# A change to a kernel

A Trainium2 kernel in Tile. Each change is traced through the code before it is run; then its result is given, and at the end why.

## The inputs

From the reference program:

~~~python
D_MODEL = 1024
BATCH = 1
SEQ = 512
DEPTH = 1
DEC_BATCH = 1
DEC_SEQ = 64
PAST_LEN = 128
CHUNK = 64
Q_BLOCK = 128
EPS = 1e-6
NEG = -1e30
D_MLSTM = D_MODEL
H_M = 4
DH_M = D_MLSTM // H_M
CONV_W = 4
H_A = 8
NOPE = 128
ROPE = 64
V_DIM = 128
Q_LORA = 384
KV_LORA = 256
D_ATT = H_A * V_DIM
ROPE_THETA = 10000.0
ATT_SCALE = (NOPE + ROPE) ** -0.5
SPLITS = (D_MLSTM, D_MLSTM, H_M, H_M, D_MLSTM, D_MLSTM, Q_LORA, KV_LORA, ROPE, D_ATT, D_MODEL, D_MODEL)
N_IN = D_MLSTM * 4 + H_M * 2 + Q_LORA + KV_LORA + ROPE + D_ATT + D_MODEL * 2
kernel_name = "mlstm_mla_gated_hybrid_stream_step"
_drawn_inputs = setup_inputs
def setup_inputs(seed: int = 0) -> dict:
    key = jax.random.key(seed)
    ks = jax.random.split(key, 32)
    f32 = jnp.float32
    def nrm(k, shape, scale):
        return jax.random.normal(k, shape, f32) * scale
    def gain(k, shape):
        return 1.0 + 0.02 * jax.random.normal(k, shape, f32)
    b_i = nrm(ks[0], (DEPTH, H_M), 0.1)
    b_f = jnp.linspace(3.0, 6.0, H_M, dtype=f32)[None, :] + nrm(ks[1], (DEPTH, H_M), 0.1)
    return {
        "x_prompt": nrm(ks[2], (BATCH, SEQ, D_MODEL), 1.0),
        "x_sample": nrm(ks[3], (DEC_BATCH, DEC_SEQ, D_MODEL), 1.0),
        "cache_ckv": nrm(ks[4], (DEPTH, DEC_BATCH, PAST_LEN, KV_LORA), 1.0),
        "cache_kr": nrm(ks[5], (DEPTH, DEC_BATCH, PAST_LEN, ROPE), 1.0),
        "state_conv": nrm(ks[6], (DEPTH, DEC_BATCH, CONV_W - 1, D_MLSTM), 1.0),
        "state_C": nrm(ks[7], (DEPTH, DEC_BATCH, H_M, DH_M, DH_M), 0.5),
        "state_n": nrm(ks[8], (DEPTH, DEC_BATCH, H_M, DH_M), 0.5),
        "state_m": nrm(ks[9], (DEPTH, DEC_BATCH, H_M), 1.0),
        "norm_g": gain(ks[10], (DEPTH, D_MODEL)),
        "w_in": nrm(ks[11], (DEPTH, D_MODEL, N_IN), D_MODEL ** -0.5),
        "b_if": jnp.concatenate([b_i, b_f], axis=-1),
        "conv_w": nrm(ks[12], (DEPTH, CONV_W, D_MLSTM), CONV_W ** -0.5),
        "conv_b": nrm(ks[13], (DEPTH, D_MLSTM), 0.02),
        "wq_m": nrm(ks[14], (DEPTH, H_M, DH_M, DH_M), DH_M ** -0.5),
        "wk_m": nrm(ks[15], (DEPTH, H_M, DH_M, DH_M), DH_M ** -0.5),
        "hnorm_g": gain(ks[16], (DEPTH, H_M, DH_M)),
        "qn_g": gain(ks[17], (DEPTH, Q_LORA)),
        "w_uq": nrm(ks[18], (DEPTH, Q_LORA, H_A * (NOPE + ROPE)), Q_LORA ** -0.5),
        "kvn_g": gain(ks[19], (DEPTH, KV_LORA)),
        "w_ukv": nrm(ks[20], (DEPTH, KV_LORA, H_A * (NOPE + V_DIM)), KV_LORA ** -0.5),
        "g_qn": gain(ks[21], (DEPTH, NOPE)),
        "g_qr": gain(ks[22], (DEPTH, ROPE)),
        "g_kn": gain(ks[23], (DEPTH, NOPE)),
        "g_kr": gain(ks[24], (DEPTH, ROPE)),
        "w_pm": nrm(ks[25], (DEPTH, D_MLSTM, D_MODEL), D_MLSTM ** -0.5),
        "w_pa": nrm(ks[26], (DEPTH, D_ATT, D_MODEL), D_ATT ** -0.5),
        "w_out": nrm(ks[27], (DEPTH, D_MODEL, D_MODEL), D_MODEL ** -0.5),
    }
def setup_inputs(seed=0):
    import zlib
    import numpy as np
    out = dict(_drawn_inputs(seed))
    spreads = {}
    factors = {'cache_kr': 3.616,
     'hnorm_g': 8.0,
     'qn_g': 8.0,
     'kvn_g': 2.88,
     'g_qn': 8.0,
     'g_qr': 8.0,
     'g_kn': 8.0}
    for name, (base, spread) in spreads.items():
        noise = np.random.default_rng([zlib.crc32(name.encode()), seed]).standard_normal(out[name].shape)
        drawn = base * np.exp(spread * noise) if base else spread * noise
        out[name] = __import__('jax').numpy.asarray(drawn.astype(out[name].dtype))
    for name, factor in factors.items():
        out[name] = (out[name] * factor).astype(out[name].dtype)
    return out
~~~

## The kernel

This version passes the check below. Parts that the changes do not touch are left out, as marked.

~~~python
from contextlib import ExitStack
import concourse.bass as bass
from concourse import mybir
from concourse._compat import with_exitstack
F32 = mybir.dt.float32
F32R = mybir.dt.float32r
BF16 = mybir.dt.bfloat16
AF = mybir.ActivationFunctionType
ALU = mybir.AluOpType
AX = mybir.AxisListType
P = 128
D = 1024
SEQ, DEC, PAST = 512, 64, 128
T = SEQ + DEC
TK = SEQ + PAST + DEC
TP = SEQ + P
H_M, DH = 4, 256
H_A, NOPE, ROPE, VD = 8, 128, 64, 128
QL, KL = 384, 256
QH = NOPE + ROPE
KB = D // P
EPS = 1e-6
NEG = -1e30
SCALE = float(QH) ** -0.5
HT = T // 2
START = "X0 A Q X1 C0 X2 B C1 S X3 X4 T0 L T1 T3 C3 C2 C4 T2 R T4 J"
PLAN = "G0 K0 Z0 H0 Z1 K1 H1 G2 G1 Z2 P0 H2 Z3 Z4 H3 G3 K2 P1 H4 G4 Z5 Z6 H5 G5 K3 Z7 P2 H6 H7 G6 G7 P3"
O_X, O_V, O_I, O_O, O_Z = 0, 1024, 2048, 2056, 3080
O_CQ, O_KV, O_ZA, O_GM, O_GA = 4104, 4488, 4808, 5832, 6856
TILES = [(0, 128), (128, 128), (256, 128), (384, 128), (512, 64)]
KTILES = [(0, 128), (128, 128), (256, 128), (384, 128), (512, 128), (640, 64)]
@with_exitstack
def layer(ctx: ExitStack, tc, A, O):
    nc = tc.nc
    act, dve, pool, pe, sp = nc.scalar, nc.vector, nc.gpsimd, nc.tensor, nc.sync
    PSUM = bass.MemoryType.PSUM
    def mkpool(es, name, bufs=1, **kw):
        return es.enter_context(tc.tile_pool(name=name, bufs=bufs, reuse_waits="tile", **kw))
# ... lines 39 to 47 left out
    def MM():
        return [pmm.tile([P, 512], F32, tag="mm", name="mm")[:, 0:HT] for _ in range(2)]
    def SA():
        return psa.tile([P, 512], F32, tag="sa", name="sa")
    def SK():
        return psk.tile([P, 512], F32, tag="sk", name="sk")
    HALVES = (slice(0, HT), slice(HT, T))
    ident = const.tile([P, P], F32, name="ident")
    sp.dma_start(ident, A["ident"])
    mhalf = const.tile([P, 8], F32, name="mhalf")
    dve.memset(mhalf, -0.5)
    def rsqrt_of(dst, ms, n):
        pool.tensor_tensor(dst, ms, mhalf[0:n, 0:dst.shape[-1]], op=ALU.pow)
    cols = const.tile([P, 82], F32, name="cols")
    gqn_c = const.tile([P, 1], F32, name="gqn_c")
    gkn_c = cols[:, 81:82]
    def load_cols(wp):
        rows = wp.tile([82, P], F32, name="rows")
        sp.dma_start(rows[0:24], A["state_conv"].rearrange("j (b p) -> (j b) p", p=P))
        sp.dma_start(rows[24:32], A["hnorm_g"].rearrange("h (e p) -> (h e) p", p=P))
        sp.dma_start(rows[32:64], A["conv_w"].rearrange("j (b p) -> (j b) p", p=P))
        sp.dma_start(rows[64:72], A["conv_b"].rearrange("o (b p) -> (o b) p", p=P))
        sp.dma_start(rows[72:80], A["state_n"].rearrange("h (e p) -> (h e) p", p=P))
        sp.dma_start(rows[80:81], A["g_qn"])
        sp.dma_start(rows[81:82], A["g_kn"])
        cps = SK()
        pe.transpose(cps[:, 0:82], rows, ident[0:82, 0:82])
        dve.tensor_copy(cols, cps[:, 0:82])
        dve.tensor_scalar(gqn_c, cols[:, 80:81], SCALE, None, ALU.mult)
    hhi = hpool.tile([P, KB, T], F32R, name="hhi")
    hlo = hpool.tile([P, KB, T], F32R, name="hlo")
    def split_of(hi, lo, src, eng=None):
        act.copy(hi, src)
        (eng or dve).tensor_tensor(lo, src, hi.bitcast(F32), op=ALU.subtract)
    def wload(srcs, nk, n, wp=None, unit=1024):
        wp = wp or wts
        shp = lambda t: t[:, 0:nk * n].rearrange("p (k c) -> p k c", k=nk)
        raw = shp(wts.tile([P, 6 * QH], F32, tag="raw", name="raw", bufs=2))
        o = 0
        for s in srcs:
            sp.dma_start(raw[:, o:o + s.shape[0] // P], s.rearrange("(k p) c -> p k c", p=P))
            o += s.shape[0] // P
        hi = shp(wp.tile([P, unit], F32R, tag="whi", name="whi", bufs=2))
        lo = shp(wp.tile([P, unit], F32R, tag="wlo", name="wlo", bufs=2))
        split_of(hi, lo, raw)
        return hi, lo
    def gemm_f(ps, w, x, nk, c0=0, k0=0):
        whi, wlo = w
        xhi, xlo = x
        trip = [(a, b, k) for a, b in ((whi, xhi), (whi, xlo), (wlo, xhi)) for k in range(nk)]
        for j, sl in enumerate(HALVES):
            for n, (a, b, k) in enumerate(trip):
                pe.matmul(ps[j], a[:, k0 + k, c0:c0 + P], b[:, k, sl], start=(n == 0), stop=(n == len(trip) - 1))
    def both(hs, ks):
        for i, x in enumerate((hhi, hlo)):
            pool.tensor_copy(hs[:, ks, i * DEC:(i + 1) * DEC], x[:, ks, SEQ:T].bitcast(F32))
    def gemm_s(out, ws, x, t0):
        trip = [(a[:, k], k0 + k) for k0, w in ws for a in w for k in range(a.shape[1])]
        for i, (a, k) in enumerate(trip):
            pe.matmul(out, x[:, k, t0:t0 + P], a, start=(i == 0), stop=(i == len(trip) - 1))
    def gemm_t(out, w, x, nk, t0, L, c0, n):
        whi, wlo = w
        xhi, xlo = x
        trip = [(a, b, k) for a, b in ((whi, xhi), (whi, xlo), (wlo, xhi)) for k in range(nk)]
        for i, (a, b, k) in enumerate(trip):
            pe.matmul(out, b[:, k, t0:t0 + L], a[:, k, c0:c0 + n],
                      start=(i == 0), stop=(i == len(trip) - 1))
    def fold(dst, ps):
        dve.tensor_copy(dst, ps[DEC:P])
        dve.tensor_tensor(dst, dst, ps[0:DEC], op=ALU.add)
    def fblock(wd, col, x):
        w = wload([wd[:, col:col + P]], KB, P)
        ps = MM()
        gemm_f(ps, w, x, KB)
        return ps
    hx = (hhi, hlo)
    acol = gp.tile([P, 5, 4], F32, name="acol")
    wst = gp.tile([P, 5, 4], F32, name="wst")
    emc = gp.tile([P, 5, 4], F32, name="emc")
    decB = gp.tile([P, 5, 4], F32, name="decB")
    gT = gp.tile([P, 2, 5, 4], F32, name="gT")
    dve.memset(gT[64:P, 0, 4], NEG)
    dve.memset(gT[64:P, 1, 4], 100.0)
    gscr = drm.tile([2, 20, P], F32, name="gscr")
    gmscr = drm.tile([KB, P, T], F32, name="gmscr")
    part = pp.tile([P, KB, T], F32, name="part")
    def gm_block(f, tg):
        z = fblock(A["w_in"], O_GM + f * P, hx)
        for j, sl in enumerate(HALVES):
            act.activation(tg[:, sl], z[j], AF.Tanh, scale=0.5)
        sp.dma_start(gmscr[f], tg)
    mla_es = ctx.enter_context(ExitStack())
    mp = mkpool(mla_es, "mla", side="right")
    cqhi = mp.tile([P, 3, T + DEC], F32R, name="cqhi")
    cqlo = mp.tile([P, 3, SEQ], F32R, name="cqlo")
    ckhi = mp.tile([P, 2, TK + DEC], F32R, name="ckhi")
    cklo = mp.tile([P, 2, TK - DEC], F32R, name="cklo")
    krhi = mp.tile([P, TK], F32R, name="krhi")
    krlo = mp.tile([P, TK], F32R, name="krlo")
    cgq = mp.tile([P, 5, ROPE], F32, name="cgq")
    sgq = mp.tile([P, 5, ROPE], F32, name="sgq")
    with ExitStack() as es:
        s0 = mkpool(es, "start0", side="right")
        s1 = mkpool(es, "start", side="right")
        sw = mkpool(es, "startw", side="right")
        s2 = mkpool(es, "start2", side="right")
        nB = s0.tile([P, D], F32, tag="nB", name="nB", bufs=1)
        ones = s0.tile([P, P], F32, name="ones")
        dve.memset(ones, 1.0)
        small = {}
        for name, n in (("qn_g", QL), ("kvn_g", KL), ("g_kr", ROPE), ("g_qr", ROPE), ("b_if", 8)):
            small[name] = s0.tile([P, n], F32, name=name + "_b")
        wrm = s2.tile([P, P], BF16, name="wrm")
        dve.memset(wrm, 0.0)
        wps = SK()
        for _ in range(60):
            pe.matmul(wps[:, 0:P], wrm, wrm, start=True, stop=True)
        cos2 = s2.tile([P, 5, ROPE], F32, name="cos2")
        sin2 = s2.tile([P, 5, ROPE], F32, name="sin2")
        cgk = s2.tile([P, 5, ROPE], F32, name="cgk")
        sgk = s2.tile([P, 5, ROPE], F32, name="sgk")
        gq = s2.tile([P, ROPE], F32, name="gq")
        def load_small():
            for name in list(small)[1:]:
                sp.dma_start(small[name], A[name].rearrange("o d -> (o d)").partition_broadcast(P))
            for tb, src in ((cos2, A["cos2"]), (sin2, A["sin2"])):
                sp.dma_start(tb, src)
            pool.tensor_scalar(gq, small["g_qr"], SCALE, None, ALU.mult)
            for cg, sg, g in ((cgk, sgk, small["g_kr"]), (cgq, sgq, gq)):
                pool.tensor_tensor(cg, cos2, g.unsqueeze(1).broadcast_to([P, 5, ROPE]), op=ALU.mult)
                for a, b in ((0, 32), (32, 0)):
                    pool.tensor_tensor(sg[:, :, a:a + 32], sin2[:, :, a:a + 32],
                                       g[:, b:b + 32].unsqueeze(1).broadcast_to([P, 5, 32]), op=ALU.mult)
        NKV = KL + ROPE
        wB = [sw.tile([P, KB, NKV + 8], F32R, name=f"wB{i}") for i in range(2)]
        wA = [sw.tile([P, KB, QL], F32R, name=f"wA{i}") for i in range(2)]
        hs = s2.tile([P, KB, P], F32R, name="hs")
        rif = s2.tile([P, KB, 8], F32, name="rif")
        def load_a():
            for k0 in range(0, KB, 2):
                raw = (part.rearrange("p f t -> p (f t)")[:, k0 * QL:(k0 + 2) * QL].rearrange("p (k c) -> p k c", k=2) if k0 < 6
                       else s1.tile([P, 2, QL], F32, tag="rawA", name="rawA", bufs=2))
                sp.dma_start(raw, A["w_in"][k0 * P:(k0 + 2) * P, O_CQ:O_CQ + QL].rearrange("(k p) c -> p k c", p=P))
                split_of(wA[0][:, k0:k0 + 2], wA[1][:, k0:k0 + 2], raw)
        def load_b():
            sp.dma_start(rif, A["w_in"][:, O_I:O_I + 8].rearrange("(k p) c -> p k c", p=P))
            split_of(wB[0][:, :, NKV:], wB[1][:, :, NKV:], rif)
            for k0 in range(0, KB, 2):
                raw = s1.tile([P, 2, QL], F32, tag="rawA", name="rawA", bufs=2)
                rv = raw[:, :, 0:NKV]
                sp.dma_start(rv, A["w_in"][k0 * P:(k0 + 2) * P, O_KV:O_KV + NKV].rearrange("(k p) c -> p k c", p=P))
                split_of(wB[0][:, k0:k0 + 2, 0:NKV], wB[1][:, k0:k0 + 2, 0:NKV], rv)
        def rope_t(dst, xr, cg, sg, n, L, eng):
            t = s2.tile([P, ROPE], F32, tag="rt", name="rt", bufs=2)
            eng.tensor_tensor(t[0:L, 0:32], xr[0:L, 32:64], sg[0:L, n, 0:32], op=ALU.mult)
            eng.tensor_tensor(t[0:L, 32:64], xr[0:L, 0:32], sg[0:L, n, 32:64], op=ALU.mult)
            eng.tensor_tensor(dst, xr[0:L], cg[0:L, n], op=ALU.mult)
            eng.tensor_tensor(dst, dst, t[0:L], op=ALU.add)
        def x_tile(n):
            t0, L = TILES[n]
            xt = s1.tile([P, D], F32, tag="xt", name="xt", bufs=3)
            sp.dma_start(xt[0:L], A["x_prompt"][t0:t0 + L] if n < 4 else A["x_sample"])
            if n == 0:
                sp.dma_start(nB, A["norm_g"].rearrange("o d -> (o d)").partition_broadcast(P))
            st = s1.tile([P, 8], F32, tag="st", name="st", bufs=3)
            xs = s1.tile([P, D], F32, tag="xs", name="xs", bufs=1)
            act.activation(xs[0:L], xt[0:L], AF.Square, scale=D ** -0.5, accum_out=st[0:L, 0:1])
            dve.tensor_scalar(st[0:L, 1:2], st[0:L, 0:1], EPS, None, ALU.add)
            rsqrt_of(st[0:L, 2:3], st[0:L, 1:2], L)
            dve.scalar_tensor_tensor(xs[0:L], xt[0:L], st[0:L, 2:3], nB[0:L], ALU.mult, ALU.mult)
            for q in range(2):
                ps = SA()
                for k in range(4):
                    kk = 4 * q + k
                    pe.transpose(ps[:, k * P:(k + 1) * P], xs[:, kk * P:(kk + 1) * P], ident)
                pv = ps.rearrange("p (k t) -> p k t", k=4)[:, :, 0:L]
                qk = slice(4 * q, 4 * q + 4)
# ... lines 225 to 227 left out
        def cq_tile(n):
            t0, L = TILES[n]
            ps = SK()
            cq = ps[0:L, 0:QL]
            cqn = s2.tile([P, QL], F32, tag="cqn", name="cqn", bufs=2)
            if n < 4:
                gemm_t(cq, wA, hx, KB, t0, L, 0, QL)
            else:
                gemm_s(ps[:, 0:QL], [(0, wA)], hs, 0)
                cq = cqn[0:L]
                fold(cq, ps[:, 0:QL])
            sq = s2.tile([P, QL], F32, tag="sq", name="sq", bufs=1)
            s4 = s2.tile([P, 2], F32, tag="s4", name="s4", bufs=2)
            act.activation(sq[0:L], cq, AF.Square, scale=QL ** -0.5, accum_out=s4[0:L, 0:1])
            dve.tensor_scalar(s4[0:L, 1:2], s4[0:L, 0:1], EPS, None, ALU.add)
            rsqrt_of(s4[0:L, 1:2], s4[0:L, 1:2], L)
            dve.scalar_tensor_tensor(cqn[0:L], cq, s4[0:L, 1:2], small["qn_g"][0:L], ALU.mult, ALU.mult)
            ps = SA()
            for k in range(3):
                pe.transpose(ps[:, k * P:(k + 1) * P], cqn[:, k * P:(k + 1) * P], ident)
            pv = ps.rearrange("p (k t) -> p k t", k=4)[:, 0:3, 0:L]
            split_of(cqhi[:, :, t0:t0 + L], cqlo[:, :, t0:t0 + L] if n < 4 else cqhi[:, :, T:], pv)
        def ck_tile(n):
            t0, L = TILES[n]
            ps = SK()
            if n < 4:
                gemm_t(ps[0:L, 0:NKV + 8], wB, hx, KB, t0, L, 0, NKV + 8)
            else:
                gemm_s(ps[:, 0:NKV + 8], [(0, wB)], hs, 0)
                pn = s2.tile([P, QL], F32, tag="cqn", name="cqn", bufs=2)
                fold(pn[0:L, 0:NKV + 8], ps[:, 0:NKV + 8])
                ps = pn
            ck, kr = ps[0:L, 0:KL], ps[0:L, KL:NKV]
            sq = s2.tile([P, QL], F32, tag="sq", name="sq", bufs=1)
            s4 = s2.tile([P, 4], F32, tag="s5", name="s5", bufs=2)
            act.activation(sq[0:L, 0:KL], ck, AF.Square, scale=KL ** -0.5, accum_out=s4[0:L, 0:1])
            act.activation(sq[0:L, 0:ROPE], kr, AF.Square, scale=ROPE ** -0.5, accum_out=s4[0:L, 1:2])
            dve.tensor_scalar(s4[0:L, 2:4], s4[0:L, 0:2], EPS, None, ALU.add)
            rsqrt_of(s4[0:L, 2:4], s4[0:L, 2:4], L)
            ckn = s2.tile([P, KL], F32, tag="ckn", name="ckn", bufs=2)
            dve.scalar_tensor_tensor(ckn[0:L], ck, s4[0:L, 2:3], small["kvn_g"][0:L], ALU.mult, ALU.mult)
            krn = s2.tile([P, ROPE], F32, tag="krn", name="krn", bufs=2)
            dve.tensor_scalar(krn[0:L], kr, s4[0:L, 3:4], None, ALU.mult)
            dve.tensor_tensor(gT[0:L, :, n], ps[0:L, NKV:NKV + 8].rearrange("p (a b) -> p a b", a=2),
                              small["b_if"][0:L].rearrange("p (a b) -> p a b", a=2), op=ALU.add)
            kro = s2.tile([P, 2, ROPE], F32, tag="kro", name="kro", bufs=2)
            rope_t(kro[0:L, 0], krn, cgk, sgk, n, L, pool)
# ... lines 275 to 282 left out
        def latent(ckn, kro, kt0, L):
            ps = SA()
            for k in range(2):
                pe.transpose(ps[:, k * P:(k + 1) * P], ckn[:, k * P:(k + 1) * P], ident)
            pe.transpose(ps[:, 2 * P:3 * P], kro.rearrange("p a b -> p (a b)"), ident)
            pv = ps.rearrange("p (k t) -> p k t", k=4)[:, 0:2, 0:L]
            split_of(ckhi[:, :, kt0:kt0 + L], cklo[:, :, kt0:kt0 + L] if L == P else ckhi[:, :, TK:], pv)
            split_of(krhi[:, kt0:kt0 + L], krlo[:, kt0:kt0 + L], ps[:, 2 * P:2 * P + L])
        def gates():
            gw = s0.tile([P, D], F32, tag="nB", name="gwork", bufs=1)
            g = gw[:, 7 * P:7 * P + 120].rearrange("p (a b) -> p a b", a=6)
            def gt(i):
                return g[:, i].rearrange("p (t h) -> p t h", t=5)
# ... lines 296 to 312 left out
            for q in range(2):
                pe.transpose(ps[0:20, q * P:(q + 1) * P], gT[:, q].rearrange("p t h -> p (t h)"), ident)
            dve.tensor_copy(gr[:, 2:4], ps[0:20, 0:2 * P].rearrange("p (a b) -> p a b", a=2))
            dve.tensor_tensor_scan(bb, ones[0:20], nM, 0.0, ALU.mult, ALU.add)
            dve.tensor_tensor(aa, lm, bb, op=ALU.subtract)
            dve.tensor_tensor_scan(lm, aa, aa, -3.0e38, ALU.max, ALU.max)
            ps = SA()
            pe.transpose(ps[0:1, 0:20], bb[:, P - 1:P], ident[0:20, 0:20])
            pe.transpose(ps[0:1, 32:52], lm[:, P - 1:P], ident[0:20, 0:20])
            rw = gp.tile([1, 6, 20], F32, name="mrows")
            bl, ml, m0, mx, mo, de = (rw[:, i] for i in range(6))
            dve.tensor_copy(bl, ps[0:1, 0:20])
            dve.tensor_copy(ml, ps[0:1, 32:52])
            dve.memset(m0[:, 0:4], 0.0)
            sp.dma_start(m0[:, 16:20], A["state_m"])
            for c in range(5):
                s = slice(4 * c, 4 * c + 4)
# ... lines 330 to 336 left out
            ps = SA()
            pe.matmul(ps[:, 0:20], ones[0:1], de, start=True, stop=True)
            pe.transpose(ps[0:20, 32:33], m0, ident[0:1, 0:1])
            pe.transpose(ps[0:20, 34:35], mx, ident[0:1, 0:1])
            mc = gw[0:20, 7 * P + 120:7 * P + 122]
            act.activation(decB.rearrange("p t h -> p (t h)"), ps[:, 0:20], AF.Exp)
# ... lines 343 to 350 left out
            for q, srow in enumerate((aa, ast, nm)):
                pe.transpose(ps[:, 20 * q:20 * q + 20], srow, ident[0:20, 0:20])
            pv = ps[:, 0:60].rearrange("p (q t h) -> p q t h", q=3, t=5)
            dve.tensor_copy(acol, pv[:, 0])
            act.activation(wst, pv[:, 1], AF.Exp)
            act.activation(emc, pv[:, 2], AF.Exp)
        def past():
            pk = s2.tile([P, KL], F32, tag="ckn", name="ckn", bufs=2)
            sp.dma_start(pk, A["cache_ckv"])
            pr = s2.tile([P, 2, ROPE], F32, tag="kro", name="kro", bufs=2)
            for a in range(2):
                sp.dma_start(pr[:, a], A["cache_kr"])
            latent(pk, pr, SEQ, PAST)
        def load_q():
            sp.dma_start(small["qn_g"], A["qn_g"].rearrange("o d -> (o d)").partition_broadcast(P))
        steps = {"Q": load_q, "X": x_tile, "A": load_a, "S": load_small, "B": load_b, "L": lambda: load_cols(s2), "C": cq_tile,
                 "T": ck_tile, "R": past, "J": gates,
                 "G": lambda f: gm_block(f, s1.tile([P, D], F32, tag="xt", name="tg", bufs=3)[:, 0:T])}
        for tok in START.split():
            steps[tok[0]](*(int(a) for a in tok[1:]))
    with ExitStack() as es:
        hap = mkpool(es, "ha", side="right")
# ... lines 373 to 376 left out
        def q_tile(wq, n, qT, qrT):
            t0, L = TILES[n]
            ps = SK()
            qs = ap.tile([P, 2, QH], F32, tag="qs", name="qs", bufs=2)
            pv = ps[:, 0:2 * QH].rearrange("p (h c) -> p h c", h=2)
# ... lines 382 to 387 left out
            r4 = ap.tile([P, 4], F32, tag="r4", name="r4", bufs=3)
            sq = ap.tile([P, NOPE], F32, tag="sq", name="sq", bufs=1)
            for hh in range(2):
                act.activation(sq[0:L], qs[0:L, hh, 0:NOPE], AF.Square, scale=NOPE ** -0.5, accum_out=r4[0:L, hh:hh + 1])
                act.activation(sq[0:L, 0:ROPE], qs[0:L, hh, NOPE:], AF.Square, scale=ROPE ** -0.5, accum_out=r4[0:L, 2 + hh:3 + hh])
            dve.tensor_scalar(r4[0:L], r4[0:L], EPS, None, ALU.add)
            rsqrt_of(r4[0:L], r4[0:L], L)
            qr = ap.tile([P, 2, ROPE], F32, tag="qr", name="qr", bufs=1)
# ... lines 396 to 399 left out
            t = ap.tile([P, 2, ROPE], F32, tag="rt", name="rt", bufs=1)
            for a, b in ((0, 32), (32, 0)):
                pool.tensor_tensor(t[0:L, :, a:a + 32], xr[0:L, :, b:b + 32],
                                   sgq[0:L, n, a:a + 32].unsqueeze(1).broadcast_to([L, 2, 32]), op=ALU.mult)
            pool.tensor_tensor(qr[0:L], xr[0:L], cgq[0:L, n].unsqueeze(1).broadcast_to([L, 2, ROPE]), op=ALU.mult)
            pool.tensor_tensor(qr[0:L], qr[0:L], t[0:L], op=ALU.add)
            q2 = ap.tile([P, 2, 2, ROPE], F32R, tag="q2", name="q2", bufs=1)
            dve.tensor_copy(q2[0:L, :, 0], qr[0:L])
            dve.tensor_tensor(q2[0:L, :, 1], qr[0:L], q2[0:L, :, 0].bitcast(F32), op=ALU.subtract)
            yield
            ps2 = SK()
            for hh in range(2):
                pe.transpose(ps2[:, hh * P:(hh + 1) * P], qs[:, hh, 0:NOPE], ident)
                pe.transpose(ps2[:, (2 + hh) * P:(3 + hh) * P], q2[:, hh].rearrange("p s c -> p (s c)").bitcast(F32), ident)
            for hh in range(2):
                act.activation(qT[hh][:, t0:t0 + L], ps2[:, hh * P:hh * P + L], AF.Copy, scale=gqn_c)
            dve.tensor_copy(qrT[:, :, t0:t0 + L], ps2.rearrange("p (k t) -> p k t", k=4)[:, 2:4, 0:L])
            yield
        def k_tile(wk, n, kT, v):
            t0, L = KTILES[n]
            ps = SK()
            pv = ps.rearrange("p (h c) -> p h c", h=2)
            kn = ap.tile([P, 2, NOPE], F32, tag="kn", name="kn", bufs=2)
# ... lines 423 to 430 left out
            r2 = ap.tile([P, 2], F32, tag="r2", name="r2", bufs=3)
            sq = ap.tile([P, NOPE], F32, tag="sq", name="sq", bufs=1)
# ... lines 433 to 438 left out
            yield
            ps2 = SK()
            for hh in range(2):
                pe.transpose(ps2[:, hh * P:(hh + 1) * P], kn[:, hh], ident)
            for hh in range(2):
                act.activation(kT[hh][:, t0:t0 + L], ps2[:, hh * P:hh * P + L], AF.Copy, scale=gkn_c)
            yield
        pt5 = aq.tile([P, 2 * P], F32, name="pt5")
        pool.memset(pt5[:, PAST + DEC:2 * P], 0.0)
        def soft(ps, L, n, pt=None):
            pt = aq.tile([P, n], F32, tag=f"P{n}", name=f"P{n}", bufs=1) if pt is None else pt
            sc = ap.tile([P, 4], F32, tag="sc", name="sc", bufs=4)
            dve.tensor_reduce(sc[0:L, 0:1], ps, AX.X, ALU.max, negate=True)
            act.activation(pt[0:L, 0:n], ps, AF.Exp, bias=sc[0:L, 0:1], accum_out=sc[0:L, 1:2])
            dve.reciprocal(sc[0:L, 2:3], sc[0:L, 1:2])
            dve.tensor_scalar(pt[0:L, 0:n], pt[0:L, 0:n], sc[0:L, 2:3], 0.5, ALU.mult, ALU.mult)
            return pt
        def z_block(h):
            z = fblock(A["w_in"], O_ZA + h * P, hx)
            za = aq.tile([P, T], F32, tag="za", name="za", bufs=2)
            for j, sl in enumerate(HALVES):
                act.activation(za[:, sl], z[j], AF.Tanh, scale=0.5)
                dve.scalar_tensor_tensor(za[:, sl], za[:, sl], 1.0, z[j], ALU.add, ALU.mult)
            return za
        def head(hh, qT, qrT, kT, v, za, ha):
            pts = []
            for i in range(4):
                n, q0 = P * (i + 1), P * i
                ps = SA()
                pe.matmul(ps[:, 0:n], qT[hh][:, q0:q0 + P], kT[hh][:, 0:n], start=True, stop=False)
                for kr in (krhi, krlo):
                    pe.matmul(ps[:, 0:n], qrT[:, hh, q0:q0 + P], kr[:, 0:n], start=False, stop=(kr is krlo))
# ... lines 471 to 473 left out
            nk = PAST + DEC
            pe.matmul(ps[:, 0:nk], qT[hh][:, SEQ:TP], kT[hh][:, SEQ:TK], start=True, stop=False)
            for kr in (krhi, krlo):
                pe.matmul(ps[:, 0:nk], qrT[:, hh, SEQ:TP], kr[:, SEQ:TK], start=False, stop=(kr is krlo))
            soft(ps[:, 0:nk], P, nk, pt5[:, 0:nk])
            pT = aq.tile([P, 10 * P], F32, tag="pT", name="pT", bufs=1)
            off = []
            o = 0
            for j in range(4):
                w = (4 - j) * P
                ps = SA()
                for i in range(j, 4):
                    pe.transpose(ps[:, (i - j) * P:(i - j + 1) * P], pts[i][:, j * P:(j + 1) * P], ident)
                (act.copy if j % 2 else dve.tensor_copy)(pT[:, o:o + w], ps[:, 0:w])
                off.append(o)
                o += w
            ps = SA()
            for j in range(2):
                pe.transpose(ps[:, j * P:(j + 1) * P], pt5[:, j * P:(j + 1) * P], ident)
            pTs = aq.tile([P, 2, DEC], F32, tag="pTs", name="pTs", bufs=1)
            act.copy(pTs, ps.rearrange("p (k t) -> p k t", k=4)[:, 0:2, 0:DEC])
# ... lines 495 to 498 left out
            dve.tensor_tensor(za[:, 0:SEQ], of, za[:, 0:SEQ], op=ALU.mult)
            pe.matmul(ps[:, 256:256 + DEC], v[:, 4, hh], pTs[:, 0], start=True, stop=False)
            pe.matmul(ps[:, 256:256 + DEC], v[:, 5, hh], pTs[:, 1], start=False, stop=True)
            dve.tensor_tensor(za[:, SEQ:T], ps[:, 256:256 + DEC], za[:, SEQ:T], op=ALU.mult)
            split_of(ha[0][:, hh], ha[1][:, hh], za)
        def kq(p):
            qT = [aq.tile([P, TP], F32, tag="qT", name="qT", bufs=4) for _ in range(2)]
            qrT = aq.tile([P, 2, TP], F32R, tag="qrT", name="qrT", bufs=2)
# ... lines 507 to 509 left out
            kT = [ak.tile([P, TK], F32, tag="kT", name="kT", bufs=4) for _ in range(2)]
            v = ak.tile([P, 6, 2, VD], F32, tag="v", name="v", bufs=2)
            pool.memset(v[DEC:P, 5], 0.0)
            wk = wload([A["w_ukv"][:, 512 * p:512 * (p + 1)]], 2, 512, cw, 6 * QH)
            wq = wload([A["w_uq"][:, 2 * QH * p:2 * QH * (p + 1)]], 3, 2 * QH, cw, 6 * QH)
            run = []
            for g in [k_tile(wk, n, kT, v) for n in range(6)] + [q_tile(wq, n, qT, qrT) for n in range(5)]:
# ... lines 517 to 523 left out
        def proj_a(p, ha):
            for c in range(2):
                w = wload([A["w_pa"][2 * P * p:2 * P * (p + 1), 512 * c:512 * (c + 1)]], 2, 512)
                for e in range(4):
                    f = 4 * c + e
                    ps = MM()
                    gemm_f(ps, w, ha, 2, c0=e * P)
                    for j, sl in enumerate(HALVES):
                        if p == 0:
                            act.copy(part[:, f, sl], ps[j])
                        else:
                            dve.tensor_tensor(part[:, f, sl], part[:, f, sl], ps[j], op=ALU.add)
        tens, zas, has = {}, {}, {}
        for tok in PLAN.split():
# ... lines 538 to 540 left out
            elif kind == "G":
                gm_block(i, aq.tile([P, T], F32, tag="tg", name="tg", bufs=1))
            elif kind == "Z":
                zas[i] = z_block(i)
            elif kind == "H":
                if i % 2 == 0:
                    has[i // 2] = [hap.tile([P, 2, T], F32R, tag=f"ha{k}", name=f"ha{k}", bufs=1) for k in range(2)]
# ... lines 548 to 551 left out
    def ga_block(f, wp):
        tg = wp.tile([P, T], F32, tag="tg", name="tg", bufs=1)
        z = fblock(A["w_in"], O_GA + f * P, hx)
        for j, sl in enumerate(HALVES):
            act.activation(tg[:, sl], z[j], AF.Tanh, scale=0.5)
        dve.scalar_tensor_tensor(part[:, f], tg, 1.0, part[:, f], ALU.add, ALU.mult)
    NP = 3 + T + 3
    DV = DH + 2
    with ExitStack() as es:
        lp = mkpool(es, "mlstm", side="right")
        hmp = mkpool(es, "hm", side="right")
        hmhi = hmp.tile([P, KB, T], F32R, name="hmhi")
        hmlo = hmp.tile([P, KB, T], F32R, name="hmlo")
        mask = lp.tile([P, P], F32, name="mask")
        pool.memset(mask, 0.0)
        pool.affine_select(mask, mask, pattern=[[1, P]], compare_op=ALU.is_ge, fill=NEG, base=0, channel_multiplier=-1)
        stash = lp.tile([P, 2, 3, KB], F32, name="stash")
        nstash = lp.tile([P, 2, H_M, 2], F32, name="nstash")
# ... lines 570 to 572 left out
        def conv_block(b, uhi, ulo, e):
            ps = fblock(A["w_in"], O_X + b * P, hx)
            xp = lp.tile([P, NP], F32, tag="xp", name="xp", bufs=1)
# ... lines 576 to 582 left out
            W = NP - 3
            acc = lp.tile([P, W], F32, tag="acc", name="acc", bufs=2)
# ... lines 585 to 587 left out
            th = lp.tile([P, W], F32, tag="th", name="th", bufs=1)
# ... lines 589 to 592 left out
        def v_block(b, va, e):
            ps = fblock(A["w_in"], O_V + b * P, hx)
            vf = lp.tile([P, TP], F32, tag="vf", name="vf", bufs=1)
# ... lines 596 to 606 left out
        def gate_block(b, gate, e):
            ps = fblock(A["w_in"], O_O + b * P, hx)
            to = lp.tile([P, T], F32, tag="to", name="to", bufs=1)
            for j, sl in enumerate(HALVES):
                act.activation(to[:, sl], ps[j], AF.Tanh, scale=0.5)
            ps = fblock(A["w_in"], O_Z + b * P, hx)
            tz = lp.tile([P, T], F32, tag="tz", name="tz", bufs=1)
            for j, sl in enumerate(HALVES):
                act.activation(tz[:, sl], ps[j], AF.Tanh, scale=0.5)
                dve.scalar_tensor_tensor(tz[:, sl], tz[:, sl], 1.0, ps[j], ALU.add, ALU.mult)
            dve.scalar_tensor_tensor(gate[:, e], to, 1.0, tz, ALU.add, ALU.mult)
        def mhead(h):
            uhi = lp.tile([P, 2, T], F32R, tag="uhi", name="uhi", bufs=1)
            ulo = lp.tile([P, 2, T], F32R, tag="ulo", name="ulo", bufs=1)
            for e in range(2):
                conv_block(2 * h + e, uhi, ulo, e)
            gate = lp.tile([P, 2, T], F32, tag="gate", name="gate", bufs=2)
            for e in range(2):
                gate_block(2 * h + e, gate, e)
            hgB = lp.tile([P, DH], F32, tag="hgB", name="hgB", bufs=2)
            sp.dma_start(hgB, A["hnorm_g"][h].partition_broadcast(P))
            pool.tensor_scalar(hgB, hgB, 0.25, None, ALU.mult)
            va = [lp.tile([P, 5, DV], F32R, tag=f"va{i}", name=f"va{i}", bufs=1) for i in range(2)]
# ... lines 630 to 632 left out
            for e in range(2):
                v_block(2 * h + e, va, e)
            w = wload([A["wq_m"][h], A["wk_m"][h]], 4, DH)
            qf = lp.tile([P, 2, TP], F32, tag="qf", name="qf", bufs=1)
            kf = lp.tile([P, 2, TP], F32, tag="kf", name="kf", bufs=1)
            pool.memset(qf[:, :, T:TP], 0.0)
            pool.memset(kf[:, :, T:TP], 0.0)
            for dst, k0, s in ((qf, 0, 0.5), (kf, 2, 0.5 / 16.0)):
                for e in range(2):
                    ps = MM()
                    gemm_f(ps, w, (uhi, ulo), 2, c0=e * P, k0=k0)
                    for j, sl in enumerate(HALVES):
                        act.activation(dst[:, e, sl], ps[j], AF.Copy, scale=s)
            gs = gscr.rearrange("q (c h) t -> q h c t", h=H_M)
            E = lp.tile([P, 5, P], F32, tag="E", name="E", bufs=1)
            wi = lp.tile([P, 5, P], F32, tag="wi", name="wi", bufs=1)
            sp.dma_start(E, gs[0, h].partition_broadcast(P))
            sp.dma_start(wi, gs[1, h].partition_broadcast(P))
            for c in range(5):
                dve.scalar_tensor_tensor(E[:, c], E[:, c], acol[:, c, h:h + 1], mask, ALU.add, ALU.add)
            act.activation(E, E, AF.Exp)
            tm = lp.tile([P, 2, T], F32, tag="tm", name="tm", bufs=1)
            Chl = [lp.tile([P, 2, DV], F32R, tag=f"C{i}", name=f"C{i}", bufs=1) for i in range(2)]
            C = {}
            def three(out, a, b, first, last):
                for i, (x, y) in enumerate(((a[0], b[0]), (a[0], b[1]), (a[1], b[0]))):
                    pe.matmul(out, x, y, start=(first and i == 0), stop=(last and i == 2))
            for c in (4, 0, 1, 2, 3):
# ... lines 661 to 663 left out
                if c in (0, 4):
                    C[s] = lp.tile([P, 2, DV], F32, tag="Cf", name="Cf", bufs=2)
# ... lines 666 to 670 left out
                if inter:
                    split_of(Chl[0], Chl[1], Cc)
                ps = SK()
                for e in range(2):
                    pe.matmul(ps[0:L, 0:L], kf[:, e, t0:t0 + L], qf[:, e, t0:t0 + L], start=(e == 0), stop=(e == 1))
                SE = lp.tile([P, P], F32, tag="SE", name="SE", bufs=2)
                dve.tensor_tensor(SE[0:L, 0:L], ps[0:L, 0:L], E[0:L, c, 0:L], op=ALU.mult)
                SEs = [lp.tile([P, P], F32R, tag=f"SE{i}", name=f"SE{i}", bufs=2) for i in range(2)]
                split_of(SEs[0][0:L, 0:L], SEs[1][0:L, 0:L], SE[0:L, 0:L])
                if inter:
                    qi = lp.tile([P, 2, P], F32, tag="qi", name="qi", bufs=1)
                    pool.tensor_tensor(qi[:, :, 0:L], qf[:, :, t0:t0 + L],
                                       wi[:, c, 0:L].unsqueeze(1).broadcast_to([P, 2, L]), op=ALU.mult)
                    qis = [lp.tile([P, 2, P], F32R, tag=f"qi{i}", name=f"qi{i}", bufs=1) for i in range(2)]
                    split_of(qis[0][:, :, 0:L], qis[1][:, :, 0:L], qi[:, :, 0:L], pool)
                ps = SK()
                for e in range(2):
                    pe.transpose(ps[0:L, e * P:(e + 1) * P], kf[:, e, t0:t0 + L], ident)
                kw = [lp.tile([P, DH], F32R, tag=f"kw{i}", name=f"kw{i}", bufs=2 - i) for i in range(2)]
                ws = wst[0:L, c, h:h + 1]
                act.activation(kw[0][0:L], ps[0:L, 0:DH], AF.Copy, scale=ws)
                dve.scalar_tensor_tensor(kw[1][0:L], ps[0:L, 0:DH], ws, kw[0][0:L].bitcast(F32), ALU.mult, ALU.subtract)
                nd = SA()
                three(nd[0:L, 0:DV], [x[0:L, 0:L] for x in SEs], [x[0:L, c] for x in va], True, not inter)
                if inter:
                    for e in range(2):
                        three(nd[0:L, 0:DV], [x[:, e, 0:L] for x in qis], [x[:, e] for x in Chl], False, e == 1)
                for e in range(2):
                    dc = SK()
                    three(dc[:, 0:DV], [x[0:L, e * P:(e + 1) * P] for x in kw], [x[0:L, c] for x in va], True, True)
                    if inter:
                        dve.scalar_tensor_tensor(Cc[:, e], Cc[:, e], decB[:, c, h:h + 1], dc[:, 0:DV], ALU.mult, ALU.add)
                    else:
                        dve.tensor_copy(Cc[:, e], dc[:, 0:DV])
                sc = lp.tile([P, 8], F32, tag="sc", name="sc", bufs=3)
                hn = lp.tile([P, DH], F32, tag="hn", name="hn", bufs=2)
# ... lines 707 to 715 left out
                for e in range(2):
                    pe.transpose(ps[:, e * P:e * P + L], hn[0:L, e * P:(e + 1) * P], ident[0:L, 0:L])
                n = TILES[c][1]
                dve.tensor_tensor(tm[:, :, t0:t0 + n], ps.rearrange("p (k t) -> p k t", k=4)[:, 0:2, 0:n],
                                  gate[:, :, t0:t0 + n], op=ALU.mult)
            for s, dst in ((0, Cp), (1, Cs)):
                sp.dma_start(dst[h], C[s][:, :, 0:DH])
                dve.tensor_copy(nstash[:, s, h], C[s][:, :, DH])
            split_of(hmhi[:, 2 * h:2 * h + 2], hmlo[:, 2 * h:2 * h + 2], tm)
# ... lines 725 to 728 left out
        for f in range(1, KB):
            ga_block(f, lp)
        ps = SK()
        pe.transpose(ps[0:48, 0:P], stash.rearrange("p s j b -> p (s j b)"), ident)
        pe.transpose(ps[0:16, P:2 * P], nstash.rearrange("p s h e -> p (s h e)"), ident)
        orow = lp.tile([48, P], F32, name="orow")
        nrow = lp.tile([16, P], F32, name="nrow")
# ... lines 736 to 740 left out
        hs = lp.tile([P, 2 * T], F32R, tag="uhi", name="hs", bufs=1)[:, 0:KB * P].rearrange("p (k t) -> p k t", k=KB)
        for f in range(KB):
            tg = lp.tile([P, NP if f % 3 == 0 else NP - 3], F32, tag=("xp", "th", "acc")[f % 3], name="tgm", bufs=2 if f % 3 == 2 else 1)[:, 0:T]
            sp.dma_start(tg, gmscr[f])
            ps = fblock(A["w_pm"], f * P, (hmhi, hmlo))
            mt = lp.tile([P, 5, P], F32, tag="E" if f % 2 else "wi", name="mt", bufs=1).rearrange("p a b -> p (a b)")[:, 0:T]
# ... lines 747 to 751 left out
        NB = 256
        for nb in range(D // NB):
            cs = slice(nb * NB, (nb + 1) * NB)
            w = [wload([A["w_out"][0:512, cs]], 4, NB)]
            raw = lp.tile([P, 4, NB], F32, tag="gate", name="wraw", bufs=2)
            sp.dma_start(raw, A["w_out"][512:D, cs].rearrange("(k p) c -> p k c", p=P))
            hi = lp.tile([P, 4, NB], F32R, tag=("qf", "kf")[nb % 2], name="whi2", bufs=1)
            lo = lp.tile([P, 4, NB], F32R, tag=("tm", "ulo")[nb % 2], name="wlo2", bufs=1)
            split_of(hi, lo, raw)
            w.append((hi, lo))
            for n, (t0, L) in enumerate(TILES):
                xt = lp.tile([P, NB], F32, tag="kw0", name="xr", bufs=2)
                src = A["x_prompt"][t0:t0 + L] if n < 4 else A["x_sample"]
                dst = O["y_p"][t0:t0 + L] if n < 4 else O["y_s"]
                sp.dma_start(xt[0:L], src[:, cs])
                ps = SK() if n % 2 else SA()
                y = lp.tile([P, NB], F32, tag="hn", name="y", bufs=2)
                if n == 4:
# ... lines 770 to 773 left out
                    for q, (x, u, i, k) in enumerate(trip):
                        pe.matmul(ps[0:L, 0:NB], x[:, 4 * u + k, t0:t0 + L], w[u][i][:, k], start=(q == 0), stop=(q == len(trip) - 1))
                dve.scalar_tensor_tensor(y[0:L], ps[0:L, 0:NB], 0.5, xt[0:L], ALU.mult, ALU.add)
                sp.dma_start(dst[:, cs], y[0:L])
_IN = {
    "x_prompt": (512, 1024), "x_sample": (64, 1024), "cache_ckv": (128, 256), "cache_kr": (128, 64),
    "state_conv": (3, 1024), "state_C": (1024, 256), "state_n": (4, 256), "state_m": (1, 4),
    "norm_g": (1, 1024), "w_in": (1024, 7880), "b_if": (1, 8), "conv_w": (4, 1024), "conv_b": (1, 1024),
    "wq_m": (4, 256, 256), "wk_m": (4, 256, 256), "hnorm_g": (4, 256), "qn_g": (1, 384), "w_uq": (384, 1536),
    "kvn_g": (1, 256), "w_ukv": (256, 2048), "g_qn": (1, 128), "g_qr": (1, 64), "g_kn": (1, 128), "g_kr": (1, 64),
    "w_pm": (1024, 1024), "w_pa": (1024, 1024), "w_out": (1024, 1024),
}
_OUT = [
    ("y_p", (512, 1024), (1, 512, 1024)), ("y_s", (64, 1024), (1, 64, 1024)),
    ("ckv_p", (512, 256), (1, 1, 512, 256)), ("kr_p", (512, 64), (1, 1, 512, 64)),
    ("conv_p", (3, 1024), (1, 1, 3, 1024)), ("C_p", (1024, 256), (1, 1, 4, 256, 256)),
# ... lines 790 to 794 left out
def kernel(**inputs):
    import numpy as np
    import concourse.bacc as _bacc
    import concourse.tile as _tile
    from concourse.bass_utils import run_bass_kernel_spmd as _run
    nc = _bacc.Bacc("TRN2", target_bir_lowering=False, num_devices=1, dynamic_dma_scratch_size=1024)
    arrays, A, O = {}, {}, {}
    def add(name, a):
        arrays["in_" + name] = a
        A[name] = nc.dram_tensor("in_" + name, a.shape, F32, kind="ExternalInput").ap()
    for name, shape in _IN.items():
        add(name, np.ascontiguousarray(inputs[name]).reshape(shape))
    half = ROPE // 2
    inv = np.power(np.float32(10000.0), -np.arange(half, dtype=np.float32) / np.float32(half)).astype(np.float32)
    pos = np.concatenate([np.arange(SEQ), PAST + np.arange(P)]).astype(np.float32)
    ang = pos[:, None] * inv[None, :]
    cos, sin = np.cos(ang).astype(np.float32), np.sin(ang).astype(np.float32)
    lay = lambda a: np.ascontiguousarray(a.reshape(5, P, ROPE).transpose(1, 0, 2))
    add("cos2", lay(np.concatenate([cos, cos], axis=1)))
    add("sin2", lay(np.concatenate([-sin, sin], axis=1)))
    add("ident", np.eye(P, dtype=np.float32))
    for name, shape, _ in _OUT:
        O[name] = nc.dram_tensor("out_" + name, shape, F32, kind="ExternalOutput").ap()
    with _tile.TileContext(nc, schedule_with_timeline_sim=True) as tc:
        layer(tc, A, O)
    r = _run(nc, [arrays], core_ids=[0])
    return tuple(r.results[0]["out_" + name].reshape(full) for name, _, full in _OUT)
~~~

## The check

Each version is built for the chip and then run in the instruction-level simulator with its race detector on. The run must end, and the outputs must be finite and agree with the reference within bounds. A version can fail by a data race, a semaphore race, a deadlock, NaN or inf, wrong values, a read of memory that it has not written, or a refusal by the build. The simulator fills memory that was never written with NaN and refuses most reads of bytes that still belong to an earlier tile. Tile gives a tile its slot at its first write; tiles of one tag take their slots in the order in which the code first writes them, while other ready work may be reordered; a deadlock over slots is found when the kernel is built.

## Change 1, to the kernel above

~~~diff
--- before.py
+++ after.py
@@ -19,11 +19,12 @@
 QL, KL = 384, 256
 QH = NOPE + ROPE
 KB = D // P
+NVEC = D + QL + KL + 2 * ROPE + 8
 EPS = 1e-6
 NEG = -1e30
 SCALE = float(QH) ** -0.5
 HT = T // 2
-START = "X0 A Q X1 C0 X2 B C1 S X3 X4 T0 L T1 T3 C3 C2 C4 T2 R T4 J"
+START = "X0 A X1 C0 X2 B C1 S X3 X4 T0 L T1 T3 C3 C2 C4 T2 T4 R J"
 PLAN = "G0 K0 Z0 H0 Z1 K1 H1 G2 G1 Z2 P0 H2 Z3 Z4 H3 G3 K2 P1 H4 G4 Z5 Z6 H5 G5 K3 Z7 P2 H6 H7 G6 G7 P3"
 O_X, O_V, O_I, O_O, O_Z = 0, 1024, 2048, 2056, 3080
 O_CQ, O_KV, O_ZA, O_GM, O_GA = 4104, 4488, 4808, 5832, 6856
@@ -53,7 +54,6 @@
         return psk.tile([P, 512], F32, tag="sk", name="sk")
     HALVES = (slice(0, HT), slice(HT, T))
     ident = const.tile([P, P], F32, name="ident")
-    sp.dma_start(ident, A["ident"])
     mhalf = const.tile([P, 8], F32, name="mhalf")
     dve.memset(mhalf, -0.5)
     def rsqrt_of(dst, ms, n):
@@ -63,13 +63,7 @@
     gkn_c = cols[:, 81:82]
     def load_cols(wp):
         rows = wp.tile([82, P], F32, name="rows")
-        sp.dma_start(rows[0:24], A["state_conv"].rearrange("j (b p) -> (j b) p", p=P))
-        sp.dma_start(rows[24:32], A["hnorm_g"].rearrange("h (e p) -> (h e) p", p=P))
-        sp.dma_start(rows[32:64], A["conv_w"].rearrange("j (b p) -> (j b) p", p=P))
-        sp.dma_start(rows[64:72], A["conv_b"].rearrange("o (b p) -> (o b) p", p=P))
-        sp.dma_start(rows[72:80], A["state_n"].rearrange("h (e p) -> (h e) p", p=P))
-        sp.dma_start(rows[80:81], A["g_qn"])
-        sp.dma_start(rows[81:82], A["g_kn"])
+        sp.dma_start(rows, A["rows"])
         cps = SK()
         pe.transpose(cps[:, 0:82], rows, ident[0:82, 0:82])
         dve.tensor_copy(cols, cps[:, 0:82])
@@ -154,24 +148,32 @@
         nB = s0.tile([P, D], F32, tag="nB", name="nB", bufs=1)
         ones = s0.tile([P, P], F32, name="ones")
         dve.memset(ones, 1.0)
-        small = {}
+        smallB = s0.tile([P, NVEC - D], F32, name="smallB")
+        small, o = {}, 0
         for name, n in (("qn_g", QL), ("kvn_g", KL), ("g_kr", ROPE), ("g_qr", ROPE), ("b_if", 8)):
-            small[name] = s0.tile([P, n], F32, name=name + "_b")
+            small[name] = smallB[:, o:o + n]
+            o += n
+        vec = s2.tile([1, NVEC], F32, name="vec")
+        def load_vec():
+            sp.dma_start(vec, A["vec"])
+            sp.dma_start(ident, A["ident"])
+            for o, n, dst in ((0, 512, nB[:, 0:512]), (512, 512, nB[:, 512:D]), (D, 512, smallB[:, 0:512]),
+                              (D + 512, NVEC - D - 512, smallB[:, 512:])):
+                ps = SK()
+                pe.matmul(ps[:, 0:n], ones[0:1], vec[:, o:o + n], start=True, stop=True)
+                dve.tensor_copy(dst, ps[:, 0:n])
         wrm = s2.tile([P, P], BF16, name="wrm")
         dve.memset(wrm, 0.0)
         wps = SK()
-        for _ in range(60):
+        for _ in range(24):
             pe.matmul(wps[:, 0:P], wrm, wrm, start=True, stop=True)
-        cos2 = s2.tile([P, 5, ROPE], F32, name="cos2")
-        sin2 = s2.tile([P, 5, ROPE], F32, name="sin2")
+        cs2 = s2.tile([P, 2, 5, ROPE], F32, name="cs2")
+        cos2, sin2 = cs2[:, 0], cs2[:, 1]
         cgk = s2.tile([P, 5, ROPE], F32, name="cgk")
         sgk = s2.tile([P, 5, ROPE], F32, name="sgk")
         gq = s2.tile([P, ROPE], F32, name="gq")
         def load_small():
-            for name in list(small)[1:]:
-                sp.dma_start(small[name], A[name].rearrange("o d -> (o d)").partition_broadcast(P))
-            for tb, src in ((cos2, A["cos2"]), (sin2, A["sin2"])):
-                sp.dma_start(tb, src)
+            sp.dma_start(cs2, A["cs2"])
             pool.tensor_scalar(gq, small["g_qr"], SCALE, None, ALU.mult)
             for cg, sg, g in ((cgk, sgk, small["g_kr"]), (cgq, sgq, gq)):
                 pool.tensor_tensor(cg, cos2, g.unsqueeze(1).broadcast_to([P, 5, ROPE]), op=ALU.mult)
@@ -208,7 +210,7 @@
             xt = s1.tile([P, D], F32, tag="xt", name="xt", bufs=3)
             sp.dma_start(xt[0:L], A["x_prompt"][t0:t0 + L] if n < 4 else A["x_sample"])
             if n == 0:
-                sp.dma_start(nB, A["norm_g"].rearrange("o d -> (o d)").partition_broadcast(P))
+                load_vec()
             st = s1.tile([P, 8], F32, tag="st", name="st", bufs=3)
             xs = s1.tile([P, D], F32, tag="xs", name="xs", bufs=1)
             act.activation(xs[0:L], xt[0:L], AF.Square, scale=D ** -0.5, accum_out=st[0:L, 0:1])
@@ -361,9 +363,7 @@
             for a in range(2):
                 sp.dma_start(pr[:, a], A["cache_kr"])
             latent(pk, pr, SEQ, PAST)
-        def load_q():
-            sp.dma_start(small["qn_g"], A["qn_g"].rearrange("o d -> (o d)").partition_broadcast(P))
-        steps = {"Q": load_q, "X": x_tile, "A": load_a, "S": load_small, "B": load_b, "L": lambda: load_cols(s2), "C": cq_tile,
+        steps = {"X": x_tile, "A": load_a, "S": load_small, "B": load_b, "L": lambda: load_cols(s2), "C": cq_tile,
                  "T": ck_tile, "R": past, "J": gates,
                  "G": lambda f: gm_block(f, s1.tile([P, D], F32, tag="xt", name="tg", bufs=3)[:, 0:T])}
         for tok in START.split():
@@ -777,10 +777,10 @@
                 sp.dma_start(dst[:, cs], y[0:L])
 _IN = {
     "x_prompt": (512, 1024), "x_sample": (64, 1024), "cache_ckv": (128, 256), "cache_kr": (128, 64),
-    "state_conv": (3, 1024), "state_C": (1024, 256), "state_n": (4, 256), "state_m": (1, 4),
-    "norm_g": (1, 1024), "w_in": (1024, 7880), "b_if": (1, 8), "conv_w": (4, 1024), "conv_b": (1, 1024),
-    "wq_m": (4, 256, 256), "wk_m": (4, 256, 256), "hnorm_g": (4, 256), "qn_g": (1, 384), "w_uq": (384, 1536),
-    "kvn_g": (1, 256), "w_ukv": (256, 2048), "g_qn": (1, 128), "g_qr": (1, 64), "g_kn": (1, 128), "g_kr": (1, 64),
+    "state_C": (1024, 256), "state_m": (1, 4),
+    "w_in": (1024, 7880),
+    "wq_m": (4, 256, 256), "wk_m": (4, 256, 256), "hnorm_g": (4, 256), "w_uq": (384, 1536),
+    "w_ukv": (256, 2048),
     "w_pm": (1024, 1024), "w_pa": (1024, 1024), "w_out": (1024, 1024),
 }
 _OUT = [
@@ -810,8 +810,10 @@
     ang = pos[:, None] * inv[None, :]
     cos, sin = np.cos(ang).astype(np.float32), np.sin(ang).astype(np.float32)
     lay = lambda a: np.ascontiguousarray(a.reshape(5, P, ROPE).transpose(1, 0, 2))
-    add("cos2", lay(np.concatenate([cos, cos], axis=1)))
-    add("sin2", lay(np.concatenate([-sin, sin], axis=1)))
+    add("cs2", np.stack([lay(np.concatenate([cos, cos], axis=1)), lay(np.concatenate([-sin, sin], axis=1))], axis=1))
+    given = lambda names: [np.asarray(inputs[name]) for name in names]
+    add("rows", np.concatenate([a.reshape(-1, P) for a in given(("state_conv", "hnorm_g", "conv_w", "conv_b", "state_n", "g_qn", "g_kn"))]))
+    add("vec", np.concatenate([a.reshape(1, -1) for a in given(("norm_g", "qn_g", "kvn_g", "g_kr", "g_qr", "b_if"))], axis=1))
     add("ident", np.eye(P, dtype=np.float32))
     for name, shape, _ in _OUT:
         O[name] = nc.dram_tensor("out_" + name, shape, F32, kind="ExternalOutput").ap()
~~~

### Trace

1. Hunks in order.
- `NVEC = D + QL + KL + 2 * ROPE + 8` = 1024+384+256+128+8 = 1800.
- START: `Q` removed; `T2 R T4 J` becomes `T2 T4 R J` (tags ckn, kro, cqn, sa, sk).
- The `ident` DMA leaves the top of `layer`.
- `load_cols`: seven DMAs into `rows` become one from `A["rows"]`.
- `smallB` [128, 776] in s0, with `small[...]` as views of it. New `vec` [1, 1800] fp32 in s2. `load_vec`: two DMAs, four matmuls into tag sk, four DVE copies into `nB` and `smallB`.
- Warm-up matmuls 60 → 24 on `wps`.
- `cos2` and `sin2` become views of `cs2` [128, 2, 5, 64], loaded by one DMA.
- `x_tile(0)` calls `load_vec()` in place of the `nB` broadcast DMA.
- `load_q` removed.
- `_IN` loses twelve names; the host adds `cs2`, `rows`, `vec`.

2. Does `vec` line up with its destinations? The host order is norm_g 0:1024, qn_g 1024:1408, kvn_g 1408:1664, g_kr 1664:1728, g_qr 1728:1792, b_if 1792:1800.
The `small` offsets in `smallB` are qn_g 0:384, kvn_g 384:640, g_kr 640:704, g_qr 704:768, b_if 768:776. Each is the `vec` offset minus 1024.
The four trips:
- (0, 512) → `nB[:, 0:512]`
- (512, 512) → `nB[:, 512:1024]`
- (1024, 512) → `smallB[:, 0:512]`
- (1536, 264) → `smallB[:, 512:776]`

The last ends at 1800 = NVEC. All columns of both tiles are written. The loop's `o` is local to `load_vec` and does not disturb the outer `o`.

3. Is the new matmul legal? `ones[0:1]` is [1, 128] fp32 stationary and `vec[:, o:o+n]` is [1, n] fp32 moving, both starting at partition 0. The output `ps[:, 0:n]` is [128, n]. The Trainium skill (PSUM — Partial Sum Buffer) allows 512 fp32 columns per matmul, one bank; n ≤ 512 fits. `start=True, stop=True` overwrites, so stale written-bits play no part. The product is 1.0 × value with K = 1 in plain fp32. The DVE copy has one PSUM input and writes SBUF in fp32, which is allowed.

4. Who writes before the first read?
- `ones` is set by `dve.memset(ones, 1.0)` before the START loop.
- `vec` is written by its DMA directly above the matmuls.
- `nB` is first read in `scalar_tensor_tensor(xs[0:L], ..., nB[0:L], ...)`, after `load_vec()` in the same `x_tile(0)`.
- `small["qn_g"]` is first read at C0, `g_qr` and `g_kr` at S, `kvn_g` and `b_if` at T0; all follow X0.
- `ident` is first read by the transposes of `x_tile(0)`, below `load_vec()`. No printed line before the START loop reads it; the warm-up uses `wrm` only. Lines 39 to 47 precede its creation.

Every read has its writer earlier in program order.

5. Do the sk slots cycle? The order of first writes is `wps`, the four `load_vec` tiles, then C0. `wps` is released after its 24 matmuls, which wait only on the `wrm` memset. Each `load_vec` tile is released by its own DVE copy. On DVE those copies are traced before the `tensor_scalar` and `scalar_tensor_tensor` of X0, and they depend on PE alone. On PE the four matmuls precede X0's transposes. Even with one slot the chain is matmul, copy, matmul, copy, with no back edge. `gwork` shares tag nB with bufs=1; it is first written at J, after X4's last read of `nB`.

6. Host data. `rows` has state_conv 3·8 = 24 rows, hnorm_g 4·2 = 8, conv_w 32, conv_b 8, state_n 8, g_qn 1 and g_kn 1, for a total of 82. The offsets 0, 24, 32, 64, 72, 80, 81 match the old slices, and `reshape(-1, P)` gives the same `(j b) p` order. `cs2` stacks on axis 1 to [128, 2, 5, 64], the tile's shape. `hnorm_g` stays in `_IN` for `mhead`. No printed line still reads a removed `A[...]` name. Conv state and `state_n` were loaded into `rows`, and whether the left-out parts of conv_block and mhead name them directly is not shown.

7. The swap of R and T4. `latent` transposes all 128 partitions: `pe.transpose(..., ckn[:, k*P:(k+1)*P], ident)` and the whole of `kro`. For n = 4, L = 64, and `ck_tile` writes only `ckn[0:L]` and `kro[0:L, 0]` in the printed lines. Could the swap change what rows 64:128 hold?
- Old order of ckn tiles: T0, T1, T3, T2, R, T4. If the two slots go in turn, T4 inherited T2's slot.
- New order: T0, T1, T3, T2, T4, R. On the same assumption, T4 inherits T3's slot.

Either way the earlier tenant is a full 128-row tile. If T4's rows 64:128 were left to that tenant, the read would be treated alike in both orders. The same shape occurs in `x_tile(4)` and `cq_tile(4)`, which transpose full `xs` and `cqn` after writing `[0:L]`, so the check tolerates it. The call to `latent` and any fill of those rows are in lines 275 to 282, which are left out. The printed lines show no dependence on which tile came before.
Destinations: R writes `ckhi[:, :, 512:640]`, `cklo[:, :, 512:640]`, `krhi` and `krlo` 512:640. T4 writes 640:704 and `ckhi[:, :, 704:768]`. These are disjoint, so order does not alter values. R's `pk` takes a ckn slot once an earlier tile's last access has finished, and nothing in T2 waits on R. `pn` (tag cqn) in T4 follows C4 as before. J reads `gT`, last written by T4, which is still earlier.

8. Space per partition. `smallB` is 776·4 = 3104 B. The five old tiles were 1536+1024+256+256+32 = 3104 B, so s0 is unchanged. `cs2` is 2560 B, equal to the two old tables. `vec` has one partition but reserves 7200 B on all 128, so s2 grows by 7200 B.
The printed tiles alive in the start phase:
- const: 512+32+328 and a padded column, about 904
- `hhi` and `hlo`: 36864
- `part`: 18432
- gate tiles: about 500, plus `mrows` 480
- mla: 7680+6144+6144+5120+2816+2816+1280+1280 = 33280
- s0: 4096+512+3104 = 7712
- s1: rawA 6144, xt 12288, xs 4096, st 96, giving 22624
- sw: 20992+24576 = 45568
- s2 without `vec`: 256+2560+2560+256+4096+256+512+3072+1536+2048+512+1024+512 and small stats, about 19300
- `wts` (raw 9216, whi and wlo 16384): 25600, counted in case it is open from the start

The sum is about 211,260 B, and 218,460 B with `vec`. The Trainium skill (SBUF — State Buffer) gives 224 KiB = 229,376 B per partition. With `dynamic_dma_scratch_size=1024` about 228,350 B remain, a margin near 9,900 B. Pool creation in lines 39 to 47 is left out, so extra tenants cannot be counted. The reuse of `part` as staging in `load_a` suggests the phase is fairly full, but the printed tiles fit.

9. Removed blocks. The deleted DMAs carried only dependencies that Tile generates per tile, and the new writers of `nB`, `smallB`, `rows`, `cs2` and `ident` receive their own. The shorter warm-up touches only `wps`, which nothing reads.

10. Weighing. No printed line gives a certain fault. The largest remaining risk is the 7200 B of `vec`, which the sum in step 8 leaves inside the limit by roughly 10 KB. The next is the full-height transpose in T4, whose slot history keeps the same kind. The riskiest new access is the read of `ident` and `nB` in `x_tile(0)`, closed by `load_vec()` standing above both reads. The forecast is a pass.

Verdict before the run: it passes the check (chance of passing: 70 in 100).

### Result

The version passed the check.

## Why change 1 passed

A near version read memory that it had not written, or went out of bounds:

~~~text
RuntimeError: Attempt to read data for sbuf tensor nB_121 (id: 26) accessed memory that's uninitialized
~~~

From that version to this one:

~~~diff
--- before.py
+++ after.py
@@ -25,5 +25,5 @@
 SCALE = float(QH) ** -0.5
 HT = T // 2
-START = "X0 V A X1 C0 X2 B C1 S X3 X4 T0 L T1 T3 C3 C2 C4 T2 T4 R J"
+START = "X0 A X1 C0 X2 B C1 S X3 X4 T0 L T1 T3 C3 C2 C4 T2 T4 R J"
 PLAN = "G0 K0 Z0 H0 Z1 K1 H1 G2 G1 Z2 P0 H2 Z3 Z4 H3 G3 K2 P1 H4 G4 Z5 Z6 H5 G5 K3 Z7 P2 H6 H7 G6 G7 P3"
 O_X, O_V, O_I, O_O, O_Z = 0, 1024, 2048, 2056, 3080
@@ -210,4 +210,6 @@
             xt = s1.tile([P, D], F32, tag="xt", name="xt", bufs=3)
             sp.dma_start(xt[0:L], A["x_prompt"][t0:t0 + L] if n < 4 else A["x_sample"])
+            if n == 0:
+                load_vec()
             st = s1.tile([P, 8], F32, tag="st", name="st", bufs=3)
             xs = s1.tile([P, D], F32, tag="xs", name="xs", bufs=1)
@@ -362,5 +364,5 @@
                 sp.dma_start(pr[:, a], A["cache_kr"])
             latent(pk, pr, SEQ, PAST)
-        steps = {"V": load_vec, "X": x_tile, "A": load_a, "S": load_small, "B": load_b, "L": lambda: load_cols(s2), "C": cq_tile,
+        steps = {"X": x_tile, "A": load_a, "S": load_small, "B": load_b, "L": lambda: load_cols(s2), "C": cq_tile,
                  "T": ck_tile, "R": past, "J": gates,
                  "G": lambda f: gm_block(f, s1.tile([P, D], F32, tag="xt", name="tg", bufs=3)[:, 0:T])}
~~~

The change turns six broadcast DMAs and the early `ident` DMA into `load_vec()`, now the writer of `nB`, `smallB` and `ident`. The place where it could most easily break is the position of that call. The deciding rule comes from the code and the message: Tile orders accesses to a tile as the code traces them, so a read traced before the tile's first write waits on nothing.

`x_tile(0)` holds the first readers: `dve.scalar_tensor_tensor(xs[0:L], xt[0:L], st[0:L, 2:3], nB[0:L], ALU.mult, ALU.mult)` and the transposes that take `ident`. The lines `if n == 0: load_vec()` stand above both. The four copies cover `nB` columns 0:1024 and `smallB` columns 0:776, from `vec` offsets 0, 512, 1024 and 1536; the last trip is 264 wide and ends at 1800.

The near version lacks those two lines and runs `load_vec` as step `V` in `START = "X0 V A ..."`. All of `x_tile(0)` is then traced before any write of `nB`, and the message names `nB_121` as uninitialized. The message does not name the reader; that `scalar_tensor_tensor` is the only printed line that reads `nB`, and only its instance in `x_tile(0)` is traced before `V`. The transposes there would also read `ident` before its DMA (not run). The simulator pass settles nothing about a chip run.

The trace in hindsight. Step 4 decided it: it placed the first reads of `nB` and `ident` below `load_vec()` in `x_tile(0)`, the order that the near version breaks. 

Three steps rested on unseen lines or a guess. Step 6 could not see whether conv_block and mhead name a removed input. Step 7 guessed that rows 64:128 are tolerated and took T4's destinations from a left-out call. Step 8 assumed `wts` open from the start and could not count left-out pools.

The pass settles that the 7200 B of `vec` fit, that no removed `A[...]` name is read, and that the check accepts T4 before R. It does not show why the full-height transposes are accepted.

To carry over. When loads are merged into one helper, list every tile the helper writes and check that its call is traced before each tile's first read, including reads inside the step that used to load the tile itself.
